# A change to a kernel

A Trainium2 kernel in raw Bass. Each change is traced through the code before it is run; then its result is given, and at the end why.

## The inputs

From the reference program:

~~~python
D_MODEL = 1024
BATCH = 1
SEQ = 1024
DEPTH = 2
GRID_W = 64
CTX_LEN = 256
NORM_EPS = 1e-6
ROPE_BASE = 10000.0
NEG_INF = -1e30
A_HEADS = 8
A_KV_HEADS = 2
A_HEAD_DIM = 64
A_WINDOW = 128
A_BLOCK = 128
B_HEADS = 4
B_HEAD_DIM = 128
B_CONV = 3
B_CHUNK = 64
C_HEADS = 16
C_NOPE = 64
C_ROPE = 32
C_V = 64
C_Q_RANK = 384
C_KV_RANK = 256
C_QBLOCK = 128
FFN_HIDDEN = ((8 * D_MODEL + 3 * 256 - 1) // (3 * 256)) * 256
A_Q_W = A_HEADS * A_HEAD_DIM
A_KV_W = A_KV_HEADS * A_HEAD_DIM
B_W = B_HEADS * B_HEAD_DIM
AB_SIZES = (A_Q_W, A_KV_W, A_KV_W, 3 * B_W, B_W, 2 * B_HEADS, 2 * B_HEADS)
AB_IN = sum(AB_SIZES)
AB_SPLITS = tuple(int(s) for s in np.cumsum(AB_SIZES)[:-1])
AB_OUT = A_Q_W + B_W
C_IN = C_Q_RANK + C_KV_RANK + C_ROPE
C_SPLITS = (C_Q_RANK, C_Q_RANK + C_KV_RANK)
C_OUT = C_HEADS * C_V
kernel_name = "hybrid_dit_swa_gdn_mla"
_drawn_inputs = setup_inputs
def setup_inputs(seed: int = 0) -> dict:
    key = jax.random.key(seed)
    ks = jax.random.split(key, 24)
    n_even = (DEPTH + 1) // 2
    n_odd = DEPTH // 2
    f32 = jnp.float32
    def nrm(k, shape, fan_in):
        return jax.random.normal(k, shape, f32) * fan_in ** -0.5
    dt = jnp.exp(jax.random.uniform(ks[13], (n_even, 2, B_HEADS), f32, np.log(1e-3), np.log(1e-1)))
    return {
        "x": jax.random.normal(ks[0], (BATCH, SEQ, D_MODEL), f32),
        "c": jax.random.normal(ks[1], (BATCH, D_MODEL), f32),
        "ctx": jax.random.normal(ks[2], (BATCH, CTX_LEN, D_MODEL), f32),
        "c_ctx": jax.random.normal(ks[3], (D_MODEL,), f32),
        "mod_w": nrm(ks[4], (DEPTH, D_MODEL, 6 * D_MODEL), D_MODEL),
        "mod_b": 0.02 * jax.random.normal(ks[5], (DEPTH, 6 * D_MODEL), f32),
        "norm_gains": 1.0 + 0.05 * jax.random.normal(ks[6], (DEPTH, 4, D_MODEL), f32),
        "ffn_w_gate": nrm(ks[7], (DEPTH, D_MODEL, FFN_HIDDEN), D_MODEL),
        "ffn_w_up": nrm(ks[8], (DEPTH, D_MODEL, FFN_HIDDEN), D_MODEL),
        "ffn_w_down": nrm(ks[9], (DEPTH, FFN_HIDDEN, D_MODEL), FFN_HIDDEN),
        "ab_w_in": nrm(ks[10], (n_even, D_MODEL, AB_IN), D_MODEL),
        "ab_sink": 0.5 * jax.random.normal(ks[11], (n_even, A_HEADS), f32),
        "ab_conv": nrm(ks[12], (n_even, B_CONV, 3 * B_W), B_CONV),
        "ab_a_log": jnp.log(jax.random.uniform(ks[14], (n_even, 2, B_HEADS), f32, 1.0, 16.0)),
        "ab_dt_bias": dt + jnp.log(-jnp.expm1(-dt)),
        "ab_out_norm": 1.0 + 0.05 * jax.random.normal(ks[15], (n_even, B_HEAD_DIM), f32),
        "ab_w_out": nrm(ks[16], (n_even, AB_OUT, D_MODEL), AB_OUT),
        "mla_w_in": nrm(ks[17], (n_odd, D_MODEL, C_IN), D_MODEL),
        "mla_q_norm": 1.0 + 0.05 * jax.random.normal(ks[18], (n_odd, C_Q_RANK), f32),
        "mla_kv_norm": 1.0 + 0.05 * jax.random.normal(ks[19], (n_odd, C_KV_RANK), f32),
        "mla_w_qb": nrm(ks[20], (n_odd, C_Q_RANK, C_HEADS * (C_NOPE + C_ROPE)), C_Q_RANK),
        "mla_w_kvb": nrm(ks[21], (n_odd, C_KV_RANK, C_HEADS * (C_NOPE + C_V)), C_KV_RANK),
        "mla_w_out": nrm(ks[22], (n_odd, C_OUT, D_MODEL), C_OUT),
    }
def setup_inputs(seed=0):
    import zlib
    import numpy as np
    out = dict(_drawn_inputs(seed))
    spreads = {}
    factors = {'ab_sink': 8.0, 'mla_q_norm': 8.0, 'mla_kv_norm': 2.751}
    for name, (base, spread) in spreads.items():
        noise = np.random.default_rng([zlib.crc32(name.encode()), seed]).standard_normal(out[name].shape)
        drawn = base * np.exp(spread * noise) if base else spread * noise
        out[name] = __import__('jax').numpy.asarray(drawn.astype(out[name].dtype))
    for name, factor in factors.items():
        out[name] = (out[name] * factor).astype(out[name].dtype)
    return out
~~~

## The kernel

This version passes the check below. Parts that the changes do not touch are left out, as marked.

~~~python
from contextlib import ExitStack
import numpy as np
import concourse.bass as bass
from concourse import mybir
ALU = mybir.AluOpType
ACT = mybir.ActivationFunctionType
F32 = mybir.dt.float32
AX_X = mybir.AxisListType.X
P = 128
D_MODEL, SEQ, CTX_LEN, DEPTH, GRID_W = 1024, 1024, 256, 2, 64
EPS = 1e-6
TOK = SEQ + CTX_LEN
KD = D_MODEL // P
NT, CT = TOK // P, CTX_LEN // P
LT = NT - CT
A_HEADS, A_KV, A_DIM = 8, 2, 64
B_HEADS, B_DIM = 4, 128
C_HEADS, C_NOPE, C_ROPE, C_V = 16, 64, 32, 64
C_QK = C_NOPE + C_ROPE
# ... lines 20 to 24 left out
ALL_CHUNKS = ((0, 512), (512, 512), (1024, 256))
LAT_CHUNKS = ((256, 512), (768, 512))
# ... lines 27 to 32 left out
def give(eng, sems, n=1):
    for s in sems:
        eng.sem_inc(s, n)
class Stage:
    used_semaphores = []
    def __init__(self, nc, name):
        self.nc, self.name, self.stack = nc, name, ExitStack()
# ... lines 40 to 49 left out
    def sb(self, name, *shape):
        return self.stack.enter_context(self.nc.sbuf_tensor(f"{self.name}_{name}", list(shape), F32))
    def ps(self, name, *shape):
        return self.stack.enter_context(self.nc.psum_tensor(f"{self.name}_{name}", list(shape), F32))
    def sem(self, name, n=None):
        sems = [self.nc.alloc_semaphore(f"{self.name}_{name}{i}") for i in range(n or 1)]
        Stage.used_semaphores += sems
        return sems if n else sems[0]
# ... lines 58 to 67 left out
        turned = [st.ps("turned_a", P, P), st.ps("turned_b", P, P)]
        loaded, cleared, transposed, columns = st.sem("loaded"), st.sem("cleared"), st.sem("transposed"), st.sem("columns")
# ... lines 70 to 107 left out
def adaln(nc, a, sb):
    NG, NS = 12, 3
# ... lines 110 to 113 left out
        w_in, w_free = st.sem("w_in", NS), st.sem("w_free", NS)
        out_full, out_free = st.sem("out_full", NS), st.sem("out_free", NS)
        mod_done, coef_step = st.sem("mod_done"), st.sem("coef_step")
        b_lo, _ = rows_at(ROWS_A, "mod_b")
        g_lo, _ = rows_at(ROWS_B, "norm_gains")
# ... lines 119 to 166 left out
def norms(nc, a, sb, name, segs, layer_y=None, y=None, layer_u=None, u=None):
# ... lines 168 to 170 left out
        stat = st.sb("stat", P, 2, 2, 4)
# ... lines 172 to 174 left out
        act_step, root, sub, eps_set = st.sem("act_step"), st.sem("root"), st.sem("sub"), st.sem("eps_set")
# ... lines 176 to 179 left out
            tmp = st.sb("tmp", P, D_MODEL)
# ... lines 181 to 313 left out
        w_in, w_free = st.sem("w_in", 2), st.sem("w_free", 2)
# ... lines 315 to 366 left out
        w_in, w_free = st.sem("w_in", 2), st.sem("w_free", 2)
        gate_full, up_full = st.sem("gate_full", nch), st.sem("up_full", nch)
        silu_full, pair_free = st.sem("silu_full", nch), st.sem("pair_free", nch)
        done = st.sem("done")
# ... lines 371 to 422 left out
        sums = st.ps("sums", P, 2, NT, nh)
        loaded, raw_full, step, act_step = st.sem("loaded"), st.sem("raw_full"), st.sem("step"), st.sem("act_step")
# ... lines 425 to 452 left out
                def done(ins, n=1):
                    ins.then_inc(step, 1)
                    dve.wait_ge(step, 1).then_inc(step, -1)
# ... lines 456 to 487 left out
                def done(ins):
                    ins.then_inc(act_step, 1)
                    act.wait_ge(act_step, 1).then_inc(act_step, -1)
# ... lines 491 to 502 left out
def conv_qkv(nc, a, sb, pb, qkv_dram):
    c_lo, _ = rows_at(ROWS_B, "conv")
    with Stage(nc, "conv") as st:
# ... lines 506 to 510 left out
        eps_set, step, act_step = st.sem("eps_set"), st.sem("step"), st.sem("act_step")
# ... lines 512 to 514 left out
        with nc.Block() as block:
# ... lines 516 to 542 left out
            def _(act):
                act.wait_ge(eps_set, 1)
                for b0, scale in groups:
                    with act.Fori(0, 2) as i:
                        for s in range(2):
                            act.wait_ge(y_full[s], 1).then_inc(y_full[s], -1)
                            ins = act.activation(z[s][:, :], y[s][:, :], ACT.Silu)
# ... lines 550 to 583 left out
def window_prepare(nc, a, sb, pa, k_dup, v_tok):
    with Stage(nc, "wprep") as st:
        names = ("swap", "dup0", "dup1", "dupswap0", "dupswap1")
        m = {n: st.sb(n, P, P) for n in names}
        cos, sin = st.sb("cos", P, TOK), st.sb("sin", P, TOK)
        tmp = [st.sb(f"tmp{i}", P, 512) for i in range(2)]
        rot = [st.ps(f"rot{j}", P, 512) for j in range(4)]
        vt = [st.ps(f"vt{j}", P, 512) for j in range(3)]
        loaded, full, free, step, v_full = st.sem("loaded"), st.sem("full", 4), st.sem("free", 4), st.sem("step"), st.sem("v_full")
# ... lines 593 to 618 left out
                def done(ins, n=1):
                    ins.then_inc(step, 1)
                    dve.wait_ge(step, 1).then_inc(step, -1)
# ... lines 622 to 649 left out
def window_attention(nc, a, sb, pa, k_dup, v_tok, x):
    W = 3 * P
    KEYS = CTX_LEN + W
    scale = float(A_DIM) ** -0.5
    with Stage(nc, "watt") as st:
# ... lines 655 to 660 left out
        stat = st.sb("stat", P, 2, 8)
        o_tok = [st.sb(f"o{s}", P, 4 * P) for s in range(2)]
        s_ps = [st.ps(f"sps{s}", P, 1024) for s in range(2)]
        t_ps = st.ps("tps", P, 1024)
        o_ps = [st.ps(f"ops{s}", P, 512) for s in range(2)]
        q_in, q_free = st.sem("q_in", 2), st.sem("q_free", 2)
        sink_in = st.sem("sink_in")
        s_full, s_free, s_scaled = st.sem("s_full", 2), st.sem("s_free", 2), st.sem("s_scaled", 2)
        p_full, pt_free, t_full, t_read, pt_full = st.sem("p_full", 2), st.sem("pt_free", 2), st.sem("t_full"), st.sem("t_read"), st.sem("pt_full", 2)
        o_full, o_free, sums = st.sem("o_full", 2), st.sem("o_free", 2), st.sem("sums", 2)
        step, act_step, neg_max, sexp_free, p_used = st.sem("step"), st.sem("act_step"), st.sem("neg_max", 2), st.sem("sexp_free", 2), st.sem("p_used", 2)
        o_done, ot_full, ot_free = st.sem("o_done", 2), st.sem("ot_full", 2), st.sem("ot_free", 2)
        C0 = 512 - CTX_LEN
        with nc.Block() as block:
# ... lines 675 to 685 left out
            def _(pe):
                def scores(s, h):
                    r, kv, lo = h % 2, h // (A_HEADS // A_KV), (h % 2) * A_DIM
                    pe.wait_ge(s_free[r], 1).then_inc(s_free[r], -1)
                    qh = q[s][lo:lo + A_DIM, h // 2, :]
                    pe.matmul(s_ps[r][:, C0:512], qh, k_dup[lo:lo + A_DIM, kv, P:P + CTX_LEN], start=True, stop=True)
                    pe.matmul(s_ps[r][:, 512:512 + W], qh, k[s][lo:lo + A_DIM, kv, :], start=True, stop=True).then_inc(s_full[r], 1)
                def values(s, h, t):
                    r, kv = h % 2, h // (A_HEADS // A_KV)
                    pe.wait_ge(p_full[r], 1).then_inc(p_full[r], -1)
                    pe.wait_ge(t_read, 1).then_inc(t_read, -1)
                    for j in range(KEYS // P):
                        mm = pe.transpose(t_ps[:, j * P:(j + 1) * P], s_sb[r][:, j * P:(j + 1) * P], sb["ident"][:, :])
                    mm.then_inc(t_full, 1)
                    pe.wait_ge(pt_full[r], 1).then_inc(pt_full[r], -1)
                    pe.wait_ge(o_free[r], 1).then_inc(o_free[r], -1)
                    for j in range(KEYS // P):
                        v = (v_tok[:, 1 + j, kv * A_DIM:(kv + 1) * A_DIM] if j < CT
                             else v_tok[:, bass.ds(t + (j - CT), 1), kv * A_DIM:(kv + 1) * A_DIM].rearrange("p o n -> p (o n)"))
                        mm = pe.matmul(o_ps[r][:, 0:A_DIM], p_t[r][:, j * P:(j + 1) * P], v, start=(j == 0), stop=(j == KEYS // P - 1))
                    mm.then_inc(o_full[r], 1)
# ... lines 707 to 721 left out
            def _(dve):
                def done(ins):
                    ins.then_inc(step, 1)
                    dve.wait_ge(step, 1).then_inc(step, -1)
# ... lines 726 to 745 left out
                def weighted(s, h):
                    r = h % 2
                    dve.wait_ge(t_full, 1).then_inc(t_full, -1)
                    dve.sem_inc(p_used[r], 1)
                    done(dve.tensor_copy(p_t[r][:, :], t_ps[:, 0:KEYS]))
                    dve.sem_inc(t_read, 1)
                    dve.sem_inc(pt_full[r], 1)
                    dve.wait_ge(sums[r], 1).then_inc(sums[r], -1)
                    done(dve.tensor_tensor(stat[:, r, 4:5], stat[:, r, 2:3], stat[:, r, 3:4], ALU.add))
                    done(dve.reciprocal(stat[:, r, 5:6], stat[:, r, 4:5]))
                    dve.wait_ge(o_full[r], 1).then_inc(o_full[r], -1)
                    done(dve.tensor_scalar(o_tok[s][:, h * A_DIM:(h + 1) * A_DIM], o_ps[r][:, 0:A_DIM], stat[:, r, 5:6], None, ALU.mult))
                    dve.sem_inc(o_free[r], 1)
# ... lines 759 to 772 left out
            def _(act):
                act.wait_ge(sink_in, 16)
                with act.Fori(0, NT // 2) as i:
                    for s in range(2):
                        for h in range(A_HEADS):
# ... lines 778 to 780 left out
                            act.activation(s_sb[r][:, :], s_sb[r][:, :], ACT.Exp, bias=stat[:, r, 1:2],
                                           accum_out=stat[:, r, 2:3]).then_inc(act_step, 1)
# ... lines 783 to 785 left out
def delta_rule(nc, a, sb, qkv_dram, cols, o_dirs):
    HP = [P, B_HEADS, P]
    with Stage(nc, "delta") as st:
# ... lines 789 to 795 left out
        E = lambda n: st.sem(n, 2)
        loaded = st.sem("loaded")
# ... lines 798 to 804 left out
        o_full, o_read, s_psum, s_full = E("o_full"), E("o_read"), E("s_psum"), E("s_full")
        step, act_step = st.sem("step"), st.sem("act_step")
# ... lines 807 to 816 left out
        with nc.Block() as block:
# ... lines 818 to 839 left out
                        pool.tensor_copy(t[d]["ld"][:, :, :], per_head(d, 0)).then_inc(ld_full[d], 1)
                over_chunks(pool, spread)
            @block.tensor
            def _(pe):
# ... lines 844 to 848 left out
                def chunk(s, tiles):
# ... lines 850 to 852 left out
                    ident = lambda h: sb["ident"][:, :]
# ... lines 854 to 899 left out
                def done(ins, *to):
                    ins.then_inc(step, 1)
                    dve.wait_ge(step, 1).then_inc(step, -1)
                    for x in to:
                        dve.sem_inc(x, 1)
# ... lines 905 to 971 left out
                        done(dve.tensor_tensor(x["vt"][:, :, :], bank[d][2][:, :, :], per_head(d, 4), ALU.mult), vn_full[d])
# ... lines 973 to 984 left out
                def done(ins, *to):
                    ins.then_inc(act_step, 1)
                    act.wait_ge(act_step, 1).then_inc(act_step, -1)
                    for x in to:
                        act.sem_inc(x, 1)
# ... lines 990 to 1007 left out
def head_norm(nc, a, sb, o_f, o_b, gate):
    g_lo, _ = rows_at(ROWS_A, "out_norm")
    with Stage(nc, "hnorm") as st:
# ... lines 1011 to 1014 left out
        eps_set, sum_full, sq_full, ss_full, rt_full, sg_full, step = (st.sem(n) for n in
            ("eps_set", "sum_full", "sq_full", "ss_full", "rt_full", "sg_full", "step"))
        act_step = st.sem("act_step")
# ... lines 1018 to 1055 left out
def latent_norms(nc, a, sb, c5, kpe, kpe_rot):
    q_lo, _ = rows_at(ROWS_A, "q_norm")
    with Stage(nc, "lnorm") as st:
# ... lines 1059 to 1061 left out
        cos, sin = st.sb("cos", P, TOK), st.sb("sin", P, TOK)
        tmp = [st.sb(f"tmp{i}", P, 512) for i in range(2)]
# ... lines 1064 to 1066 left out
        loaded, eps_set, sq_full, ss_full, act_step, rt_full, step, rot_full, rot_free = (st.sem(n) for n in
            ("loaded", "eps_set", "sq_full", "ss_full", "act_step", "rt_full", "step", "rot_full", "rot_free"))
        groups = ((range(0, 3), QR, LAT_CHUNKS), (range(3, 5), KVR, ALL_CHUNKS))
        rr = slice(C_NOPE, C_QK)
        with nc.Block() as block:
            @block.sync
            def _(sp):
                sp.dma_start(place[:, :], a["mats"][MATS.index("kpe_place")]).then_inc(loaded, 16)
                sp.dma_start(swap[:, :], a["mats"][MATS.index("kpe_swap")]).then_inc(loaded, 16)
                sp.dma_start(cos[:, :], a["rope_c"][0]).then_inc(loaded, 16)
                sp.dma_start(sin[:, :], a["rope_c"][1]).then_inc(loaded, 16)
            @block.scalar
            def _(act):
                act.wait_ge(eps_set, 1)
                for b in range(5):
                    lo = CTX_LEN if b < 3 else 0
                    act.activation(sq[b][:, lo:], c5[:, b, lo:], ACT.Square).then_inc(sq_full, 1)
                for g, (blocks, rank, chunks) in enumerate(groups):
                    for j, (t0, n) in enumerate(chunks):
                        act.wait_ge(ss_full, 1).then_inc(ss_full, -1)
                        act.activation(rt[:, g, t0:t0 + n], ss[g][j][:, 0:n], ACT.Sqrt, scale=1.0 / rank, bias=eps[:, :]).then_inc(rt_full, 1)
            @block.tensor
            def _(pe):
# ... lines 1090 to 1095 left out
                pe.wait_ge(loaded, 64)
                for j, (t0, n) in enumerate(ALL_CHUNKS):
                    pe.wait_ge(rot_free, 1).then_inc(rot_free, -1)
                    pe.matmul(rot[0][:, 0:n], place[0:C_ROPE, :], kpe[:, 0, t0:t0 + n], start=True, stop=True)
                    pe.matmul(rot[1][:, 0:n], swap[0:C_ROPE, :], kpe[:, 0, t0:t0 + n], start=True, stop=True).then_inc(rot_full, 1)
            @block.vector
            def _(dve):
                def done(ins, n=1):
                    ins.then_inc(step, 1)
                    dve.wait_ge(step, 1).then_inc(step, -1)
                dve.memset(eps[:, :], EPS).then_inc(eps_set, 1)
                dve.wait_ge(loaded, 64)
                give(dve, [rot_free])
                for g, (blocks, rank, chunks) in enumerate(groups):
                    dve.wait_ge(rt_full, len(chunks)).then_inc(rt_full, -len(chunks))
                    lo = chunks[0][0]
                    done(dve.reciprocal(rt[:, g, lo:], rt[:, g, lo:]))
                    for b in blocks:
                        dve.scalar_tensor_tensor(out=c5[:, b, lo:], in0=c5[:, b, lo:], scalar=sb["cols_a"][:, q_lo + b:q_lo + b + 1],
                                                 in1=rt[:, g, lo:], op0=ALU.mult, op1=ALU.mult)
                for j, (t0, n) in enumerate(ALL_CHUNKS):
                    dve.wait_ge(rot_full, 1).then_inc(rot_full, -1)
                    dve.tensor_tensor(tmp[0][rr, 0:n], rot[0][rr, 0:n], cos[rr, t0:t0 + n], ALU.mult).then_inc(step, 1)
                    dve.tensor_tensor(tmp[1][rr, 0:n], rot[1][rr, 0:n], sin[rr, t0:t0 + n], ALU.mult).then_inc(step, 1)
                    dve.wait_ge(step, 2).then_inc(step, -2)
                    dve.sem_inc(rot_free, 1)
                    done(dve.tensor_tensor(kpe_rot[rr, t0:t0 + n], tmp[0][rr, 0:n], tmp[1][rr, 0:n], ALU.add))
# ... lines 1123 to 1129 stand in the diff
        q_swap = st.sb("q_swap", P, P)
# ... lines 1131 to 1153 stand in the diff
                sp.dma_start(q_swap[:, :], a["mats"][MATS.index("q_swap")]).then_inc(loaded, 16)
                sp.dma_start(cos[:, :], a["rope_c"][0, :, CTX_LEN:]).then_inc(loaded, 16)
                sp.dma_start(sin[:, :], a["rope_c"][1, :, CTX_LEN:]).then_inc(loaded, 16)
                for s in range(2):
                    sp.dma_start(kt[s][rr, :], kpe_rot[rr, :]).then_inc(kpe_set, 16)
                wq_v = a["mla_w_qb"][0].rearrange("(k p) n -> p k n", p=P)
                wkv_v = a["mla_w_kvb"][0].rearrange("(k p) n -> p k n", p=P)
                with sp.Fori(0, C_HEADS // 2) as i:
                    for s in range(2):
                        sp.wait_ge(w_free[s], 1).then_inc(w_free[s], -1)
                        sp.dma_start(wq[s][:, :, :], wq_v[:, :, bass.ds((2 * i + s) * C_QK, C_QK)]).then_inc(w_in[s], 16)
                        sp.dma_start(wkv[s][:, :, :], wkv_v[:, :, bass.ds((2 * i + s) * (C_NOPE + C_V), C_NOPE + C_V)]).then_inc(w_in[s], 16)
# ... lines 1166 to 1302 stand in the diff
            return ctx.enter_context(nc.sbuf_tensor(name, list(shape), F32))
        sb = {
            "ident": sbt("ident", P, P), "ones": sbt("ones", P, P),
            "cols_a": sbt("cols_a", P, P), "cols_b": sbt("cols_b", P, P),
            "silu_c": sbt("silu_c", P, KD, 2),
            "coef": sbt("coef", P, DEPTH, 2, 2, 3, KD),
        }
        h_ctx = nc.dram_tensor("h_ctx", (CTX_LEN, D_MODEL), F32, kind="Internal").ap()
        h_lat = nc.dram_tensor("h_lat", (SEQ, D_MODEL), F32, kind="Internal").ap()
        x, cx = a["x"][0], a["ctx"][0]
        u = sbt("u", P, KD, TOK)
# ... lines 1314 to 1345 stand in the diff
                ffn_hidden(nc, f"ffn{layer}", a["ffn_w_gate"][layer], a["ffn_w_up"][layer], u, hid, chunks)
                project(nc, f"down{layer}", [(a["ffn_w_down"][layer], 0, P, KD, u, 0)], hid, FB, chunks)
# ... lines 1348 to 1353 stand in the diff
            w = a["mla_w_in"][0]
            project(nc, "in_mla", [(w, 0, P, 5, c5, 0), (w, QR + KVR, C_ROPE, 1, kpe, 0)], u, KD, ALL_CHUNKS)
            latent_norms(nc, a, sb, c5, kpe, kpe_rot)
            latent_attention(nc, a, sb, c5, kpe_rot, u)
# ... lines 1358 to 1363 stand in the diff
        norms(nc, a, sb, "res_ffn1", [(*cond_tiles[1], h_lat, out[0])], layer_y=(1, 1), y=u)
def tables():
    i = np.arange(P)
    eye = np.eye(P, dtype=np.float32)
    def pick(src, rows=P):
        m = np.zeros((P, P), np.float32)
        for out, s in enumerate(src):
            if s is not None:
                m[s, out] = 1.0
        return m
    half = A_DIM // 2
    mats = {"ident": eye, "ones": np.ones((P, P), np.float32)}
    swap = [(m // A_DIM) * A_DIM + (m % A_DIM + half) % A_DIM for m in i]
    mats["swap"] = pick(swap)
    for kv in range(2):
        mats[f"dup{kv}"] = pick([kv * A_DIM + m % A_DIM for m in i])
        mats[f"dupswap{kv}"] = pick([kv * A_DIM + (m % A_DIM + half) % A_DIM for m in i])
    hr = C_ROPE // 2
    mats["kpe_place"] = pick([m - C_NOPE if C_NOPE <= m < C_QK else None for m in i])
    mats["kpe_swap"] = pick([(m - C_NOPE + hr) % C_ROPE if C_NOPE <= m < C_QK else None for m in i])
# ... lines 1384 to 1392 left out
    def rope(dim):
# ... lines 1394 to 1399 left out
        sin = np.zeros((dim, TOK), np.float32)
# ... lines 1401 to 1408 left out
    for t in range(CT, NT):
        key = (t - CT) * P - P + np.arange(3 * P)
# ... lines 1411 to 1427 left out
~~~

## The check

Each version is built for the chip and then run in the instruction-level simulator with its race detector on. The run must end, and the outputs must be finite and agree with the reference within bounds. A version can fail by a data race, a semaphore race, a deadlock, NaN or inf, wrong values, a read of memory that it has not written, or a refusal by the build. The simulator fills memory that was never written with NaN and refuses most reads of bytes that still belong to an earlier tile.

## Change 1, to the kernel above

~~~diff
--- before.py
+++ after.py
@@ -1123,7 +1123,12 @@
 def latent_attention(nc, a, sb, c5, kpe_rot, x):
     scale = float(C_QK) ** -0.5
     NQ = LT
+    AUG = C_QK + 1
     rr = slice(C_NOPE, C_QK)
+    row = slice(C_QK, AUG)
+    F32R = mybir.dt.float32r
+    units = [(kt, half) for kt in range(NT) for half in range(2)]
+    NS, NPT, LAG = 3, 4, 2
     with Stage(nc, "latt") as st:
         wq = [st.sb(f"wq{s}", P, 3, C_QK) for s in range(2)]
         wkv = [st.sb(f"wkv{s}", P, 2, C_NOPE + C_V) for s in range(2)]
@@ -1131,23 +1136,40 @@
         cos, sin = st.sb("cos", P, SEQ), st.sb("sin", P, SEQ)
         kt = [st.sb(f"kt{s}", P, TOK) for s in range(2)]
         qt = [st.sb(f"qt{s}", P, SEQ) for s in range(2)]
-        vt = [st.sb(f"vt{s}", P, NT, C_V) for s in range(2)]
-        prob = [st.sb(f"prob{s}", P, TOK) for s in range(2)]
-        prob_t = [st.sb(f"prob_t{s}", P, TOK) for s in range(2)]
+        kt_r = st.stack.enter_context(nc.sbuf_tensor("latt_kt_r", [P, TOK], F32R))
+        qt_r = st.stack.enter_context(nc.sbuf_tensor("latt_qt_r", [P, SEQ], F32R))
+        vt = [st.sb(f"vt{s}", P, NT, C_V + 1) for s in range(2)]
+        prob = [st.sb(f"prob{r}", P, 512) for r in range(NPT)]
         tmp = st.sb("tmp", P, 512)
         o_tok = st.sb("o_tok", P, NQ, 2 * C_V)
-        stat = st.sb("stat", P, 2, 8)
-        s_ps = [st.ps(f"s{r}", P, 1536) for r in range(2)]
-        t_ps = st.ps("t", P, 512)
-        o_ps = st.ps("o", P, 512)
+        part_max = st.sb("part_max", P, NQ, 3)
+        neg_max = st.sb("neg_max", P, NQ)
+        rec = st.sb("rec", P, 2, 4)
+        s_ps = [st.ps(f"s{r}", P, 512) for r in range(NS)]
+        m_ps = [st.ps(f"m{r}", P, 512) for r in range(2)]
+        pj_ps = st.ps("pj", P, 512)
+        o_ps = [st.ps(f"o{half}", P, 4, P) for half in range(2)]
         w_in, w_free = st.sem("w_in", 2), st.sem("w_free", 2)
-        loaded, kpe_set = st.sem("loaded"), st.sem("kpe_set")
-        q_proj, q_copied, rot_full, kv_proj, proj_read = st.sem("q_proj"), st.sem("q_copied"), st.sem("rot_full"), st.sem("kv_proj"), st.sem("proj_read")
-        head_ready = st.sem("head_ready", 2)
-        s_full, s_free, neg_max, p_full, p_free, sums = (st.sem(n, 2) for n in ("s_full", "s_free", "neg_max", "p_full", "p_free", "sums"))
-        t_full, t_free, pt_full, pt_free, o_full, o_free = st.sem("t_full"), st.sem("t_free"), st.sem("pt_full"), st.sem("pt_free", 2), st.sem("o_full"), st.sem("o_free")
-        step, act_step, turn_ready, turned = st.sem("step"), st.sem("act_step"), st.sem("turn_ready"), st.sem("turned")
-        GR = ((0, 4), (4, 4), (8, 2))
+        loaded, kpe_set, ones_set, kpe_read = st.sem("loaded"), st.sem("kpe_set"), st.sem("ones_set"), st.sem("kpe_read")
+        pj_full, pj_free, q_copied = st.sem("pj_full"), st.sem("pj_free"), st.sem("q_copied")
+        r_ready, m_full, m_free, neg_ready, head_ready = st.sem("r_ready"), st.sem("m_full", 2), st.sem("m_free", 2), st.sem("neg_ready"), st.sem("head_ready")
+        rounded = st.sem("rounded")
+        s_full, s_free = st.sem("s_full", NS), st.sem("s_free", NS)
+        p_full, p_free = st.sem("p_full", NPT), st.sem("p_free", NPT)
+        o_full, o_free, step, act_step = st.sem("o_full"), st.sem("o_free"), st.sem("step"), st.sem("act_step")
+        head_used = st.sem("head_used", 2)
+        q_fixed, k_copied = st.sem("q_fixed"), st.sem("k_copied")
+        n_units = len(units)
+        def over_heads(eng, prepare, main):
+            for piece in prepare(0, 0):
+                piece()
+            with eng.Fori(0, C_HEADS // 2 - 1) as i:
+                main(0, prepare(1, 2 * i + 1))
+                main(1, prepare(0, 2 * i + 2))
+                main.pair(i)
+            main(0, prepare(1, C_HEADS - 1))
+            main(1, [])
+            main.pair(C_HEADS // 2 - 1)
         with nc.Block() as block:
             @block.sync
             def _(sp):
@@ -1166,137 +1188,198 @@
             @block.tensor
             def _(pe):
                 pe.wait_ge(loaded, 48)
-                pe.wait_ge(kpe_set, 32)
-                def project_head(s):
-                    pe.wait_ge(w_in[s], 32).then_inc(w_in[s], -32)
-                    pe.wait_ge(s_free[0], 1).then_inc(s_free[0], -1)
-                    pe.wait_ge(s_free[1], 1).then_inc(s_free[1], -1)
-                    for j, (t0, n) in enumerate(LAT_CHUNKS):
+                pe.wait_ge(ones_set, 1)
+                def prepare(s, h):
+                    def query(j):
+                        t0, n = LAT_CHUNKS[j]
+                        if j == 0:
+                            pe.wait_ge(w_in[s], 32).then_inc(w_in[s], -32)
+                        pe.wait_ge(pj_free, 1).then_inc(pj_free, -1)
                         for k in range(3):
-                            mm = pe.matmul(s_ps[0][0:C_QK, j * 512:j * 512 + n], wq[s][:, k, :], c5[:, k, t0:t0 + n], start=(k == 0), stop=(k == 2))
-                    mm.then_inc(q_proj, 1)
-                    for j, (t0, n) in enumerate(ALL_CHUNKS):
+                            mm = pe.matmul(pj_ps[0:C_QK, 0:n], wq[s][:, k, :], c5[:, k, t0:t0 + n], start=(k == 0), stop=(k == 2))
+                        mm.then_inc(pj_full, 1)
+                    def rotate(j):
+                        pe.wait_ge(q_copied, 1).then_inc(q_copied, -1)
+                        pe.wait_ge(pj_free, 1).then_inc(pj_free, -1)
+                        pe.matmul(pj_ps[:, :], q_swap[0:C_QK, :], qt[s][0:C_QK, j * 512:(j + 1) * 512], start=True, stop=True).then_inc(pj_full, 1)
+                    def key(j):
+                        t0, n = ALL_CHUNKS[j]
+                        pe.wait_ge(pj_free, 1).then_inc(pj_free, -1)
                         for k in range(2):
-                            mm = pe.matmul(s_ps[1][0:C_NOPE, t0:t0 + n], wkv[s][:, k, 0:C_NOPE], c5[:, 3 + k, t0:t0 + n], start=(k == 0), stop=(k == 1))
-                    mm.then_inc(kv_proj, 1)
-                    pe.wait_ge(q_copied, 1).then_inc(q_copied, -1)
-                    for j, (t0, n) in enumerate(LAT_CHUNKS):
-                        mm = pe.matmul(s_ps[0][:, j * 512:j * 512 + n], q_swap[0:C_QK, :], qt[s][0:C_QK, j * 512:j * 512 + n], start=True, stop=True)
-                    mm.then_inc(rot_full, 1)
-                    pe.wait_ge(proj_read, 1).then_inc(proj_read, -1)
-                    for t in range(NT):
-                        for k in range(2):
-                            mm = pe.matmul(s_ps[1][:, t * C_V:(t + 1) * C_V], c5[:, 3 + k, t * P:(t + 1) * P], wkv[s][:, k, C_NOPE:], start=(k == 0), stop=(k == 1))
-                    mm.then_inc(kv_proj, 1)
-                def scores(s, qb):
-                    r = qb % 2
+                            mm = pe.matmul(pj_ps[0:C_NOPE, 0:n], wkv[s][:, k, 0:C_NOPE], c5[:, 3 + k, t0:t0 + n], start=(k == 0), stop=(k == 1))
+                        mm.then_inc(pj_full, 1)
+                    def value(t0, t1):
+                        pe.wait_ge(pj_free, 1).then_inc(pj_free, -1)
+                        for t in range(t0, t1):
+                            for k in range(2):
+                                mm = pe.matmul(pj_ps[:, (t - t0) * C_V:(t - t0 + 1) * C_V], c5[:, 3 + k, t * P:(t + 1) * P], wkv[s][:, k, C_NOPE:], start=(k == 0), stop=(k == 1))
+                        mm.then_inc(pj_full, 1)
+                    def maxima(qb, j):
+                        if qb == 0 and j == 0:
+                            pe.wait_ge(r_ready, 1).then_inc(r_ready, -1)
+                        t0, n = ALL_CHUNKS[j]
+                        r = (3 * qb + j) % 2
+                        pe.wait_ge(m_free[r], 1).then_inc(m_free[r], -1)
+                        pe.matmul(m_ps[r][:, 0:n], qt_r[0:C_QK, qb * P:(qb + 1) * P], kt_r[0:C_QK, t0:t0 + n], start=True, stop=True).then_inc(m_full[r], 1)
+                    def negated(j):
+                        if j == 0:
+                            pe.wait_ge(neg_ready, 1).then_inc(neg_ready, -1)
+                        pe.wait_ge(pj_free, 1).then_inc(pj_free, -1)
+                        for q in range(4):
+                            mm = pe.matmul(pj_ps[C_QK:AUG, q * P:(q + 1) * P], neg_max[:, 4 * j + q:4 * j + q + 1], sb["ident"][:, :], start=True, stop=True)
+                        mm.then_inc(pj_full, 1)
+                    return ([lambda j=j: query(j) for j in range(2)] + [lambda: key(0), lambda: rotate(0), lambda: key(1), lambda: rotate(1), lambda: key(2)]
+                            + [lambda: value(0, 8), lambda: value(8, NT)] + [lambda: None] * 4
+                            + [lambda q=q, j=j: maxima(q, j) for q in range(NQ) for j in range(3)]
+                            + [lambda j=j: negated(j) for j in range(2)])
+                def scores(s, n):
+                    t, half = units[n]
+                    r = n % NS
                     pe.wait_ge(s_free[r], 1).then_inc(s_free[r], -1)
-                    for j, (t0, n) in enumerate(ALL_CHUNKS):
-                        mm = pe.matmul(s_ps[r][:, t0:t0 + n], qt[s][0:C_QK, qb * P:(qb + 1) * P], kt[s][0:C_QK, t0:t0 + n], start=True, stop=True)
-                    mm.then_inc(s_full[r], 1)
-                def values(s, qb):
-                    r = qb % 2
+                    pe.matmul(s_ps[r][:, :], kt[s][0:AUG, t * P:(t + 1) * P], qt[s][0:AUG, half * 512:(half + 1) * 512], start=True, stop=True).then_inc(s_full[r], 1)
+                def values(s, n):
+                    t, half = units[n]
+                    r = n % NPT
+                    if n == 0:
+                        pe.wait_ge(o_free, 1).then_inc(o_free, -1)
                     pe.wait_ge(p_full[r], 1).then_inc(p_full[r], -1)
-                    for g, (t0, n) in enumerate(GR):
-                        pe.wait_ge(t_free, 1).then_inc(t_free, -1)
-                        for t in range(t0, t0 + n):
-                            mm = pe.transpose(t_ps[:, (t - t0) * P:(t - t0 + 1) * P], prob[r][:, t * P:(t + 1) * P], sb["ident"][:, :])
-                        mm.then_inc(t_full, 1)
-                    pe.wait_ge(o_free, 1).then_inc(o_free, -1)
-                    pe.wait_ge(pt_full, 1).then_inc(pt_full, -1)
-                    for t in range(NT):
-                        mm = pe.matmul(o_ps[:, 0:C_V], prob_t[r][:, t * P:(t + 1) * P], vt[s][:, t, :], start=(t == 0), stop=(t == NT - 1))
-                    mm.then_inc(o_full, 1)
-                with pe.Fori(0, C_HEADS // 2) as i:
-                    for s in range(2):
-                        project_head(s)
-                        pe.wait_ge(head_ready[s], 1).then_inc(head_ready[s], -1)
-                        scores(s, 0)
-                        for qb in range(NQ):
-                            if qb + 1 < NQ:
-                                scores(s, qb + 1)
-                            values(s, qb)
-                    pe.wait_ge(turn_ready, 1).then_inc(turn_ready, -1)
-                    for b in range(NQ // 4):
-                        pe.wait_ge(t_free, 1).then_inc(t_free, -1)
+                    for q in range(4):
+                        mm = pe.matmul(o_ps[half][:, q, 0:C_V + 1], prob[r][:, q * P:(q + 1) * P], vt[s][:, t, :],
+                                       start=(t == 0 and q == 0), stop=(t == NT - 1), skip_group_check=True)
+                    mm.then_inc(p_free[r], 1)
+                def main(s, pieces):
+                    pieces = list(pieces)
+                    pe.wait_ge(head_ready, 1).then_inc(head_ready, -1)
+                    for n in range(n_units + LAG):
+                        if n < n_units:
+                            scores(s, n)
+                        if n < n_units and pieces:
+                            pieces.pop(0)()
+                        if n >= LAG:
+                            values(s, n - LAG)
+                        if n < n_units and pieces:
+                            pieces.pop(0)()
+                    assert not pieces
+                    pe.drain().then_inc(o_full, 1)
+                def pair(i):
+                    pe.wait_ge(head_used[0], 1).then_inc(head_used[0], -1)
+                    for j in range(2):
+                        pe.wait_ge(pj_free, 1).then_inc(pj_free, -1)
                         for q in range(4):
-                            mm = pe.transpose(t_ps[:, q * P:(q + 1) * P], o_tok[:, 4 * b + q, :], sb["ident"][:, :])
-                        mm.then_inc(turned, 1)
+                            mm = pe.transpose(pj_ps[:, q * P:(q + 1) * P], o_tok[:, 4 * j + q, :], sb["ident"][:, :])
+                        mm.then_inc(pj_full, 1)
+                main.pair = pair
+                over_heads(pe, prepare, main)
             @block.vector
             def _(dve):
-                def done(ins):
+                def done(ins, *to):
                     ins.then_inc(step, 1)
                     dve.wait_ge(step, 1).then_inc(step, -1)
+                    for x_ in to:
+                        dve.sem_inc(x_, 1)
                 dve.wait_ge(loaded, 48)
-                for g in (w_free, s_free, p_free):
+                dve.wait_ge(kpe_set, 32)
+                for g in (w_free, m_free):
                     give(dve, g)
-                give(dve, [t_free, o_free])
-                def head(s):
-                    dve.wait_ge(q_proj, 1).then_inc(q_proj, -1)
-                    done(dve.tensor_copy(qt[s][0:C_QK, :], s_ps[0][0:C_QK, 0:SEQ]))
-                    dve.sem_inc(q_copied, 1)
-                    dve.wait_ge(kv_proj, 1).then_inc(kv_proj, -1)
-                    done(dve.tensor_copy(kt[s][0:C_NOPE, :], s_ps[1][0:C_NOPE, 0:TOK]))
-                    dve.sem_inc(proj_read, 1)
-                    dve.wait_ge(rot_full, 1).then_inc(rot_full, -1)
-                    for j in range(2):
+                give(dve, [pj_free, o_free])
+                for s in range(2):
+                    dve.memset(kt[s][row, :], 1.0).then_inc(step, 1)
+                    dve.memset(vt[s][:, :, C_V:], 1.0).then_inc(step, 1)
+                dve.tensor_copy(kt_r[rr, :], kt[0][rr, :]).then_inc(step, 1)
+                dve.wait_ge(step, 5).then_inc(step, -5)
+                dve.sem_inc(ones_set, 1)
+                def prepare(s, h):
+                    def query(j):
+                        dve.wait_ge(pj_full, 1).then_inc(pj_full, -1)
+                        done(dve.tensor_copy(qt[s][0:C_QK, j * 512:(j + 1) * 512], pj_ps[0:C_QK, :]), pj_free, q_copied)
+                    def rotate(j):
                         c = slice(j * 512, (j + 1) * 512)
-                        done(dve.tensor_tensor(tmp[rr, :], s_ps[0][rr, c], sin[rr, c], ALU.mult))
+                        dve.wait_ge(pj_full, 1).then_inc(pj_full, -1)
+                        done(dve.tensor_tensor(tmp[rr, :], pj_ps[rr, :], sin[rr, c], ALU.mult), pj_free)
                         done(dve.tensor_tensor(qt[s][rr, c], qt[s][rr, c], cos[rr, c], ALU.mult))
                         done(dve.tensor_tensor(qt[s][rr, c], qt[s][rr, c], tmp[rr, :], ALU.add))
-                    dve.wait_ge(kv_proj, 1).then_inc(kv_proj, -1)
-                    dve.sem_inc(w_free[s], 1)
-                    done(dve.tensor_copy(vt[s][:, :, :], s_ps[1][:, 0:NT * C_V].rearrange("p (t d) -> p t d", d=C_V)))
-                    dve.sem_inc(s_free[0], 1)
-                    dve.sem_inc(s_free[1], 1)
-                    dve.sem_inc(head_ready[s], 1)
-                def maximum(qb):
-                    r = qb % 2
-                    dve.wait_ge(s_full[r], 1).then_inc(s_full[r], -1)
-                    done(dve.tensor_reduce(stat[:, r, 0:1], s_ps[r][:, 0:TOK], AX_X, ALU.max))
-                    done(dve.tensor_scalar(stat[:, r, 1:2], stat[:, r, 0:1], -scale, None, ALU.mult))
-                    dve.sem_inc(neg_max[r], 1)
-                def weighted(s, qb):
-                    r = qb % 2
-                    for g, (t0, n) in enumerate(GR):
-                        dve.wait_ge(t_full, 1).then_inc(t_full, -1)
-                        done(dve.tensor_copy(prob_t[r][:, t0 * P:(t0 + n) * P], t_ps[:, 0:n * P]))
-                        dve.sem_inc(t_free, 1)
-                    dve.sem_inc(p_free[r], 1)
-                    dve.sem_inc(pt_full, 1)
-                    dve.wait_ge(sums[r], 1).then_inc(sums[r], -1)
-                    done(dve.reciprocal(stat[:, r, 5:6], stat[:, r, 4:5]))
+                        if j == 1:
+                            dve.sem_inc(q_fixed, 1)
+                    def key(j):
+                        t0, n = ALL_CHUNKS[j]
+                        dve.wait_ge(pj_full, 1).then_inc(pj_full, -1)
+                        done(dve.tensor_copy(kt[s][0:C_NOPE, t0:t0 + n], pj_ps[0:C_NOPE, 0:n]), pj_free)
+                        if j == 2:
+                            dve.sem_inc(k_copied, 1)
+                    def value(t0, t1):
+                        dve.wait_ge(pj_full, 1).then_inc(pj_full, -1)
+                        if t1 == NT:
+                            dve.sem_inc(w_free[s], 1)
+                        done(dve.tensor_copy(vt[s][:, t0:t1, 0:C_V], pj_ps[:, 0:(t1 - t0) * C_V].rearrange("p (t d) -> p t d", d=C_V)), pj_free)
+                    def maxima(qb, j):
+                        t0, n = ALL_CHUNKS[j]
+                        r = (3 * qb + j) % 2
+                        dve.wait_ge(m_full[r], 1).then_inc(m_full[r], -1)
+                        done(dve.tensor_reduce(part_max[:, qb, j:j + 1], m_ps[r][:, 0:n], AX_X, ALU.max), m_free[r])
+                        if qb == NQ - 1 and j == 2:
+                            done(dve.tensor_reduce(neg_max[:, :], part_max[:, :, :], AX_X, ALU.max))
+                            done(dve.tensor_scalar(neg_max[:, :], neg_max[:, :], -1.0, None, ALU.mult), neg_ready)
+                    def negated(j):
+                        dve.wait_ge(pj_full, 1).then_inc(pj_full, -1)
+                        done(dve.tensor_copy(qt[s][row, j * 512:(j + 1) * 512], pj_ps[row, :]), pj_free)
+                        if j == 1:
+                            dve.sem_inc(head_ready, 1)
+                    return ([lambda j=j: query(j) for j in range(2)] + [lambda: key(0), lambda: rotate(0), lambda: key(1), lambda: rotate(1), lambda: key(2)]
+                            + [lambda: value(0, 8), lambda: value(8, NT)] + [lambda: None] * 4
+                            + [lambda q=q, j=j: maxima(q, j) for q in range(NQ) for j in range(3)]
+                            + [lambda j=j: negated(j) for j in range(2)])
+                def main(s, pieces):
+                    for piece in pieces:
+                        piece()
                     dve.wait_ge(o_full, 1).then_inc(o_full, -1)
-                    done(dve.tensor_scalar(o_tok[:, qb, s * C_V:(s + 1) * C_V], o_ps[:, 0:C_V], stat[:, r, 5:6], None, ALU.mult))
+                    for half in range(2):
+                        done(dve.reciprocal(rec[:, half, :], o_ps[half][:, :, C_V]))
+                        done(dve.tensor_tensor(o_tok[:, 4 * half:4 * half + 4, s * C_V:(s + 1) * C_V], o_ps[half][:, :, 0:C_V],
+                                               rec[:, half, :].rearrange("p (q o) -> p q o", o=1).to_broadcast([P, 4, C_V]), ALU.mult))
                     dve.sem_inc(o_free, 1)
-                with dve.Fori(0, C_HEADS // 2) as i:
-                    for s in range(2):
-                        head(s)
-                        maximum(0)
-                        for qb in range(NQ):
-                            if qb + 1 < NQ:
-                                maximum(qb + 1)
-                            weighted(s, qb)
-                    dve.sem_inc(turn_ready, 1)
-                    for b in range(NQ // 4):
-                        dve.wait_ge(turned, 1).then_inc(turned, -1)
-                        done(dve.tensor_copy(x[:, bass.ds(i, 1), CTX_LEN + b * 512:CTX_LEN + (b + 1) * 512], t_ps[:, :].rearrange("p (o n) -> p o n", o=1)))
-                        dve.sem_inc(t_free, 1)
+                    if s == 1:
+                        dve.sem_inc(head_used[0], 1)
+                def pair(i):
+                    for j in range(2):
+                        dve.wait_ge(pj_full, 1).then_inc(pj_full, -1)
+                        done(dve.tensor_copy(x[:, bass.ds(i, 1), CTX_LEN + j * 512:CTX_LEN + (j + 1) * 512], pj_ps[:, :].rearrange("p (o n) -> p o n", o=1)), pj_free)
+                main.pair = pair
+                over_heads(dve, prepare, main)
             @block.scalar
             def _(act):
-                with act.Fori(0, C_HEADS // 2) as i:
-                    for s in range(2):
-                        for qb in range(NQ):
-                            r = qb % 2
-                            act.wait_ge(neg_max[r], 1).then_inc(neg_max[r], -1)
-                            act.wait_ge(p_free[r], 1).then_inc(p_free[r], -1)
-                            act.activation(prob[r][:, :], s_ps[r][:, 0:TOK], ACT.Exp, scale=scale, bias=stat[:, r, 1:2],
-                                           accum_out=stat[:, r, 4:5]).then_inc(act_step, 1)
-                            act.wait_ge(act_step, 1).then_inc(act_step, -1)
-                            act.sem_inc(s_free[r], 1)
-                            act.sem_inc(p_full[r], 1)
-                            act.sem_inc(sums[r], 1)
-def program(nc, a, out):
+                give(act, s_free)
+                def prepare(s, h):
+                    def round_query(j):
+                        c = slice(j * 512, (j + 1) * 512)
+                        if j == 0:
+                            act.wait_ge(q_fixed, 1).then_inc(q_fixed, -1)
+                        act.activation(qt_r[0:C_QK, c], qt[s][0:C_QK, c], ACT.Copy).then_inc(rounded, 1)
+                    def round_key(j):
+                        t0, n = ALL_CHUNKS[j]
+                        if j == 0:
+                            act.wait_ge(k_copied, 1).then_inc(k_copied, -1)
+                        act.activation(kt_r[0:C_NOPE, t0:t0 + n], kt[s][0:C_NOPE, t0:t0 + n], ACT.Copy).then_inc(rounded, 1)
+                        if j == 2:
+                            act.wait_ge(rounded, 5).then_inc(rounded, -5)
+                            act.sem_inc(r_ready, 1)
+                    return [lambda j=j: round_query(j) for j in range(2)] + [lambda j=j: round_key(j) for j in range(3)]
+                def main(s, pieces):
+                    pieces = list(pieces)
+                    for n in range(n_units):
+                        r, b = n % NS, n % NPT
+                        act.wait_ge(s_full[r], 1).then_inc(s_full[r], -1)
+                        act.wait_ge(p_free[b], 1).then_inc(p_free[b], -1)
+                        act.activation(prob[b][:, :], s_ps[r][:, :], ACT.Exp, scale=scale).then_inc(act_step, 1)
+                        act.wait_ge(act_step, 1).then_inc(act_step, -1)
+                        act.sem_inc(s_free[r], 1)
+                        act.sem_inc(p_full[b], 1)
+                        if n >= 4 and pieces:
+                            pieces.pop(0)()
+                main.pair = lambda i: None
+                for r in range(NPT):
+                    act.sem_inc(p_free[r], 1)
+                over_heads(act, prepare, main)
+def program(nc, a, out, stop=None, dump=None):
     Stage.used_semaphores = []
     with ExitStack() as ctx:
         def sbt(name, *shape):
@@ -1314,32 +1397,52 @@
         load_constants(nc, a, sb)
         adaln(nc, a, sb)
         norms(nc, a, sb, "norm_ab", [(1, 0, CT, cx, None), (0, CT, LT, x, None)], layer_u=(0, 0), u=u)
+        if stop == "u0":
+            return dumping(nc, u[:, :, :], dump)
         x_mix = u
         qkv_dram = nc.dram_tensor("qkv_dram", (12, P, TOK), F32, kind="Internal").ap()
         cols = sbt("cols", P, NT, 2, 6, B_HEADS)
         with Stage(nc, "layer0") as l0:
             pa = l0.sb("pa", P, 10, TOK)
             decay_columns(nc, a, sb, u, cols)
+            if stop == "ld":
+                return dumping(nc, cols[:, :, :, :, :], dump)
             with Stage(nc, "layer0b") as l0b:
                 pb = l0b.sb("pb", P, 12, TOK)
                 w = a["ab_w_in"][0]
                 project(nc, "in_ab", [(w, 0, P, 6, pa, 0), (w, 2304, P, 4, pa, 6), (w, 768, P, 12, pb, 0)], u, KD, ALL_CHUNKS)
+                if stop == "pa":
+                    return dumping(nc, pa[:, :, :], dump)
                 conv_qkv(nc, a, sb, pb, qkv_dram)
+                if stop == "conv":
+                    return dumping(nc, qkv_dram, dump)
             with Stage(nc, "layer0c") as l0c:
                 k_dup = l0c.sb("k_dup", P, A_KV, (NT + 2) * P)
                 v_tok = l0c.sb("v_tok", P, NT + 2, P)
                 window_prepare(nc, a, sb, pa, k_dup, v_tok)
                 window_attention(nc, a, sb, pa, k_dup, v_tok, x_mix)
+                if stop == "oa":
+                    return dumping(nc, x_mix[:, 0:4, :], dump)
             Stage.recycle(nc)
             delta_rule(nc, a, sb, qkv_dram, cols, (x_mix[:, 4:8, :], pa[:, 0:4, :]))
+            if stop == "of":
+                return dumping(nc, x_mix[:, 4:8, :], dump)
+            if stop == "ob":
+                return dumping(nc, pa[:, 0:4, :], dump)
             head_norm(nc, a, sb, x_mix[:, 4:8, :], pa[:, 0:4, :], pa[:, 6:10, :])
+            if stop == "gn":
+                return dumping(nc, x_mix[:, 4:8, :], dump)
         Stage.recycle(nc)
         cond_tiles = ((1, 0, CT), (0, CT, LT))
         with Stage(nc, "out0") as st:
             y = st.sb("y", P, KD, TOK)
             project(nc, "out_ab", [(a["ab_w_out"][0], 0, P, KD, y, 0)], x_mix, KD, ALL_CHUNKS)
+            if stop == "y0":
+                return dumping(nc, y[:, :, :], dump)
             norms(nc, a, sb, "res_ab", [(*cond_tiles[0], cx, h_ctx), (*cond_tiles[1], x, h_lat)],
                   layer_y=(0, 0), y=y, layer_u=(0, 1), u=u)
+            if stop == "v0":
+                return dumping(nc, u[:, :, :], dump)
         def ffn(layer, chunks):
             with Stage(nc, f"hid{layer}") as f:
                 hid = f.sb("hid", P, FB, TOK)
@@ -1348,6 +1451,8 @@
         ffn(0, ALL_CHUNKS)
         norms(nc, a, sb, "res_ffn0", [(*cond_tiles[0], h_ctx, None), (*cond_tiles[1], h_lat, h_lat)],
               layer_y=(0, 1), y=u, layer_u=(1, 0), u=u)
+        if stop == "u1":
+            return dumping(nc, u[:, :, :], dump)
         Stage.recycle(nc)
         with Stage(nc, "layer1") as l1:
             c5, kpe, kpe_rot = l1.sb("c5", P, 5, TOK), l1.sb("kpe", C_ROPE, 1, TOK), l1.sb("kpe_rot", P, TOK)
@@ -1358,6 +1463,8 @@
         with Stage(nc, "out1") as st:
             y = st.sb("y", P, KD, TOK)
             project(nc, "out_mla", [(a["mla_w_out"][0], 0, P, KD, y, 0)], u, KD, LAT_CHUNKS)
+            if stop == "y1":
+                return dumping(nc, y[:, :, CTX_LEN:], dump[:, :, CTX_LEN:])
             Stage.recycle(nc)
             norms(nc, a, sb, "res_mla", [(*cond_tiles[1], h_lat, h_lat)], layer_y=(1, 0), y=y, layer_u=(1, 1), u=u)
         ffn(1, LAT_CHUNKS)
~~~

### Trace

**Step 1. Diff, hunk by hunk.**
- Names: `AUG` = 97, `row` = 96:97, `rr` = 64:96, `units` = 20 pairs (key tile, half), `NS, NPT, LAG = 3, 4, 2`.
- SBUF: adds `kt_r`, `qt_r` in float32r. `vt` gains a column, `prob` becomes four 512-wide buffers, and `part_max`, `neg_max`, `rec` replace `stat`.
- PSUM: `s_ps` x3, `m_ps` x2, `pj_ps`, `o_ps` x2.
- Semaphores: a new set, among them `r_ready`, `rounded`, `q_fixed`, `k_copied`, `o_full`.
- `over_heads`: a prologue prepares head 0, then `main(s, prepare(next))` follows for every head but the last, which runs `main(1, [])`.
- PE: pieces are interleaved with `scores` and `values`. DVE: all pieces, then the output. ACT: rounding pieces are interleaved with Exp.
- `program`: `stop`/`dump` early returns.

**Step 2. `stop`/`dump`.** With the default `stop=None`, no `dumping` call is reached. Nothing changes.

**Step 3. Space.** Each of `s_ps`, `m_ps` and `pj_ps` is 512 fp32 = 2 KiB. `o_ps` [P, 4, P] is 4 x 128 fp32 = 2 KiB. That makes 3 + 2 + 1 + 2 = 8 banks, exactly the number the chip has. SBUF growth is small: `kt_r` 5120 B and `qt_r` 4096 B, partly offset by smaller `prob` buffers. The visible allocations at this point come to roughly 142 KB per partition, well below 208 KiB.

**Step 4. Operands.** Is `pj_ps[C_QK:AUG, ...]` a legal output? It starts at partition 96, a legal column tile. With lhsT `neg_max[:, c:c+1]` (K = 128, M = 1) and the identity moving, the row receives the 128 negated maxima. Scores contract over 97 rows. Row 96 of `kt[s]` is 1.0 from the memset and row 96 of `qt[s]` is written by `negated`, so the result is s - max. `kt_r[rr]` is written by the DVE copy before `ones_set`, and rows 0:64 by ACT. `qt_r[0:96]` is written by ACT. Both are written under a float32r output. No unwritten byte appears.

**Step 5. Accumulation in `o_ps`.** Four column groups share a bank, with `start=(t == 0 and q == 0)`. The Trainium skill's PSUM page says a first matmul clears the bits of the whole bank, and later groups on disjoint columns then overwrite where their bits are clear. For t = 0, q = 1..3 therefore overwrite, and t = 1..9 add. Each half has its own bank. The sums are sound.

**Step 6. Prologue, head 0.** PE runs 39 pieces in a row: `query(0)`, `query(1)`, `key(0)`, `rotate(0)`, `key(1)`, `rotate(1)`, `key(2)`, two `value`, four `None`, 24 `maxima`, two `negated`. DVE runs the same order. `pj_free` starts at 1 and alternates with `pj_full`. `q_copied` reaches 2 and is taken twice. DVE raises `q_fixed` after `rotate(1)` and `k_copied` after `key(2)`.

ACT executes its five pieces without any unit between them: it waits for `q_fixed`, then `k_copied`, sees `rounded` reach 5, and raises `r_ready` to 1. PE at `maxima(0, 0)` takes it back to 0. The maxima alternate `m_ps[0]` and `m_ps[1]` by `(3 * qb + j) % 2`, each guarded by its `m_free`. The prologue ends with `head_ready` = 1 and `r_ready` = 0.

**Step 7. First `main` on PE, pieces against units.** In each trip n < 20 PE issues `scores(s, n)`, pops one piece, issues `values(s, n - 2)` if n >= 2, and pops another. Trip n therefore runs pieces 2n and 2n + 1. The capacity is 40 for 39 pieces, so `assert not pieces` holds. The placement is:
- n = 0: `query(0)`, `query(1)`
- n = 1: `key(0)`, `rotate(0)`
- n = 2: `key(1)`, `rotate(1)`
- n = 3: `key(2)`, `value(0, 8)`
- n = 4: `value(8, NT)`, `None`
- n = 5: `None`, `None`
- n = 6: `None`, then piece 13 = `maxima(0, 0)`

Piece 13 begins with `pe.wait_ge(r_ready, 1)`. At that moment scores 0..6 and values 0..4 have been issued, and scores 7 comes only after this wait.

**Step 8. Does ACT raise `r_ready` without scores 7?** ACT's `main` processes unit n, then pops only under `if n >= 4 and pieces`, one piece per unit:
- after n = 4: `round_query(0)`, which waits `q_fixed`, available since PE trip 2
- after n = 5: `round_query(1)`
- after n = 6: `round_key(0)`, whose `k_copied` came from PE trip 3
- after n = 7: `round_key(1)`
- after n = 8: `round_key(2)`, where `act.wait_ge(rounded, 5)` and `act.sem_inc(r_ready, 1)` stand

Before `round_key(1)` ACT must pass `act.wait_ge(s_full[r], 1)` for n = 7, r = 1. `s_full[1]` has been raised by scores 1 and 4, and both were consumed by Exp units 1 and 4. Only scores 7 raises it again, and PE is waiting for `r_ready` ahead of it.

**Step 9. Can anything break the cycle?** Could `r_ready` hold a spare count? Its only increment is in `round_key(2)`, once per prepare, and step 6 consumed the prologue's. Could PE's later scores pass the wait? The waits sit in PE's own instruction stream, and the next scores instruction stands behind the wait. The reordering the Trainium skill describes only pulls LDWEIGHTS ahead, so it does not complete a later matmul. Could DVE help? DVE has finished the `value` pieces and waits at `m_full[0]` for `maxima(0, 0)`, which is that same blocked piece. The cycle is PE on `r_ready`, ACT on `s_full[1]`, DVE on `m_full[0]`. It depends on no timing.

**Step 10. Anything earlier?** Up to this point, `rotate` reads `qt[s]` before DVE modifies it, ordered by `pj_full`. ACT's reads of `qt[s][0:96]` start after `q_fixed`, and DVE's later write touches row 96 only. The first head's `qt_r` was read by maxima whose completion DVE observed through `m_full` before it produced the next `q_fixed`. `prob` buffers are handed back by the increment on the last `values` matmul. The scores banks rotate over three `s_free` semaphores, each raised after Exp completion. No fault was found ahead of the stall.

**Step 11. Weighing.** The arithmetic, banks and prologue hold together. The interleaving does not: PE demands `r_ready` in trip 6, while ACT can give it only after unit 8. This is certain in the first `main(0, prepare(1, ...))`, on every schedule, before any latent attention output is complete. The forecast is a hang.

Verdict before the run: it deadlocks (chance of passing: 4 in 100).

### Result

The version deadlocked.

~~~text
DeadlockException: Deadlock detected!
simulate(): machine quiescent with 5 timeline(s) still parked — deadlock:
  Core 0: PE waits for ACT, ACT waits for PE.
  The program has branches, so an instruction said to be still to come may never run.
  Core 0: PE is stuck at I-8421 (EventSemaphore, just before kernel.py:1223): latt_r_ready0 (Sem137) is 0 and must be >= 1. ACT I-10065 (EventSemaphore, just before kernel.py:1372) would add 1, but comes 15 instructions after I-10050, where ACT is stuck; 2 more instructions would add to it.
  Core 0: ACT is stuck at I-10050 (EventSemaphore, just before kernel.py:1372): latt_s_full1 (Sem146) is 0 and must be >= 1. PE I-8347 (Matmult, kernel.py:1239) adds 1 on each pass of its loop, and PE is stuck in that loop at I-8421; 27 more instructions would add to it.
  Core 0: DVE is stuck at I-9478 (EventSemaphore, just before kernel.py:1318): latt_m_full0 (Sem138) is 0 and must be >= 1. PE I-8423 (Matmult, kernel.py:1223) would add 1, but comes 2 instructions after I-8421, where PE is stuck; 35 more instructions would add to it.
  Core 0: SP is stuck at I-8191 (EventSemaphore, just before kernel.py:1186): latt_w_free0 (Sem128) is 0 and must be >= 1. DVE I-9643 (EventSemaphore, just before kernel.py:1313) would add 1, but comes 165 instructions after I-9478, where DVE is stuck.
  Core 0: PL is stuck at I-10525 (EventSemaphore): barrier_Pool_Activation_PE_DVE_SP_gather (Sem96) is 0 and must be >= 4. ACT I-10516 (Drain) would add 1, but comes 463 instructions after I-10050, where ACT is stuck; 27 more instructions would add to it.
~~~

## Why change 1 failed

Another version passed the same check. Against the failing version (the hunks that bear on the fault; 3 others are left out):

~~~diff
--- before.py
+++ after.py
@@ -1373,13 +1373,14 @@
                         act.wait_ge(act_step, 1).then_inc(act_step, -1)
                         act.sem_inc(s_free[r], 1)
                         act.sem_inc(p_full[b], 1)
-                        if n >= 4 and pieces:
-                            pieces.pop(0)()
+                        for _ in range(2 if n >= 3 else 0):
+                            if pieces:
+                                pieces.pop(0)()
                 main.pair = lambda i: None
                 for r in range(NPT):
                     act.sem_inc(p_free[r], 1)
                 over_heads(act, prepare, main)
-def program(nc, a, out, stop=None, dump=None):
+def program(nc, a, out):
     Stage.used_semaphores = []
     with ExitStack() as ctx:
         def sbt(name, *shape):
~~~

PE and ACT wait on each other in the first `main(0, prepare(1, ...))`. PE runs two pieces per trip, so trip 6 issues `scores(s, 6)`, then piece 12 (`None`), `values(s, 4)` and piece 13, `maxima(0, 0)`, which does `pe.wait_ge(r_ready, 1)`. The prologue's count was already taken.

ACT gives `r_ready` in `round_key(2)`. Under `if n >= 4 and pieces` its five pieces fall after units 4 to 8. ACT therefore needs unit 7 first, and stops at `act.wait_ge(s_full[r], 1)` with r = 7 % 3 = 1. Only `scores(s, 7)` raises that, and it stands behind PE's wait. The message agrees: I-10065 comes 15 instructions after I-10050, which is exactly the code from unit 7's wait to `act.sem_inc(r_ready, 1)`. DVE at `latt_m_full0` and SP at `latt_w_free0` only follow.

The repair, `for _ in range(2 if n >= 3 else 0)`, places the pieces after units 3, 3, 4, 4 and 5. `r_ready` then needs only scores 5, issued before trip 6; `key(2)` is issued in trip 3, before ACT's wait on `k_copied` after unit 4. This cures the cycle.

The rule comes from the code: each engine's waits stand in its own program order. A chip would hang too, since the debugging page names unsatisfiable semaphore waits as a cause of hangs (not run).

The trace in hindsight. The forecast was right, by the true cause. Steps 7 and 8 decided it: `r_ready` is demanded in PE trip 6 but given only after ACT unit 8. The parked waits, `latt_r_ready0`, `latt_s_full1` and `latt_m_full0`, are the three that step 9 named. Step 9 wrongly counts DVE into the cycle: the cycle is PE and ACT alone, and DVE only waits behind PE's stalled `maxima(0, 0)`.

Step 3 has one false statement: "SBUF growth is small", "partly offset by smaller `prob` buffers". `prob` and `prob_t` took 20480 B and the new `prob` takes 8192 B, a saving of 12288 B. `kt_r` and `qt_r` add 9216 B, the `vt` column 80 B and the statistics buffers 96 B net, so use falls by 2896 B. The rough total of 142 KB recounts correctly.

The result leaves the values themselves untested in this version.

To carry over. When work for the next stage is interleaved by hand into several engines' loops, tabulate for each handoff the trip in which one engine demands it and the unit after which the other gives it, and check that the giver needs nothing issued behind the demand.
